# A change to a kernel

A Trainium2 kernel in Tile. Each change is traced through the code before it is run; then its result is given, and at the end why.

## The inputs

From the reference program:

~~~python
D_MODEL = 1024
BATCH = 1
SEQ = 512
DEPTH = 2
N_EVEN = (DEPTH + 1) // 2
N_ODD = DEPTH // 2
HG_HEADS = 4
HG_DK = 128
HG_DV = 128
HG_WIDTH = HG_HEADS * HG_DK
HG_CHUNK = 32
CV_CH = D_MODEL - HG_HEADS * HG_DV
CV_K = 31
IN_COLS = 4 * HG_WIDTH + 2 * CV_CH
POOL_WINDOWS = (2, 4, 8, 16)
POOL_GROUPS = len(POOL_WINDOWS)
POOL_CH = D_MODEL // POOL_GROUPS
MEM_LEN = 256
XA_HEADS = 4
XA_DH = D_MODEL // XA_HEADS
D_FF = -(-(8 * D_MODEL) // (3 * 256)) * 256
ALPHA = (2 * DEPTH) ** 0.25
BETA = (8 * DEPTH) ** -0.25
LN_EPS = 1e-5
RMS_EPS = 1e-6
N_A_LAYERS = DEPTH // 2
N_B_LAYERS = DEPTH - N_A_LAYERS
GLA_HEADS = 4
GLA_KEY_DIM = D_MODEL // 2
GLA_VAL_DIM = D_MODEL
GLA_HK = GLA_KEY_DIM // GLA_HEADS
GLA_HV = GLA_VAL_DIM // GLA_HEADS
GLA_GATE_RANK = 16
GLA_GATE_NORM = 16.0
GLA_CHUNK = 64
A_PROJ = 2 * GLA_KEY_DIM + 2 * GLA_VAL_DIM + GLA_GATE_RANK
SWA_HEAD_DIM = 64
SWA_Q_HEADS = D_MODEL // SWA_HEAD_DIM
SWA_GROUP = 8
SWA_KV_HEADS = SWA_Q_HEADS // SWA_GROUP
def setup_inputs(seed=0):
    out = dict(first_inputs(seed))
    for name, value in second_inputs(seed + 1).items():
        if name != "x":
            out[name + "_2"] = value
    return out
def setup_inputs(seed=0):
    import zlib
    import numpy as np
    out = dict(_drawn_inputs(seed))
    spreads = {}
    factors = {'lb_param': 4.502,
     'mem_ln_g': 8.0,
     'mem_ln_b': 3.469,
     'hg_norm_g': 8.0,
     'cv_b': 5.804,
     'cv_ln_g': 8.0,
     'cv_ln_b': 8.0,
     'pool_scale': 6.3,
     'a_onorm_2': 4.872,
     'kv_norm_2': 8.0,
     'b_sinks_2': 35.172,
     'ln_mlp_2': 3.784,
     'ln_final_2': 7.449}
    for name, (base, spread) in spreads.items():
        noise = np.random.default_rng([zlib.crc32(name.encode()), seed]).standard_normal(out[name].shape)
        drawn = base * np.exp(spread * noise) if base else spread * noise
        out[name] = __import__('jax').numpy.asarray(drawn.astype(out[name].dtype))
    for name, factor in factors.items():
        out[name] = (out[name] * factor).astype(out[name].dtype)
    return out
~~~

## The kernel

This version passes the check below.

~~~python
from contextlib import ExitStack, contextmanager
import numpy as np
import concourse.bass as bass
import concourse.bacc as bacc
import concourse.tile as tile
from concourse import mybir
from concourse.bass_utils import run_bass_kernel_spmd
F32 = mybir.dt.float32
F32R = mybir.dt.float32r
I32 = mybir.dt.int32
AF = mybir.ActivationFunctionType
ALU = mybir.AluOpType
AX = mybir.AxisListType
ALPHA = 4.0 ** 0.25
LN_EPS = 1e-5
RMS_EPS = 1e-6
HG_SCALE_KEYS = 128
D_FF = 2816
IDENT = 0
TRI = 128
REV = 256
POOLR = 384
NCONST = 448
TRI_B = 448
REV_B = 576
NSHAPE = 704
EACH = ((0,), (1,), (2,), (3,))
HALVES = ((0, 1), (2, 3))
BIAS_W = 384
def shape_constants():
    c = np.zeros((128, NSHAPE), np.float32)
    i = np.arange(128)
    c[:, IDENT:IDENT + 128] = np.eye(128)
    for size, tri, rev in ((32, TRI, REV), (64, TRI_B, REV_B)):
        same = (i[:, None] // size) == (i[None, :] // size)
        c[:, tri:tri + 128] = same & (i[:, None] <= i[None, :])
        c[:, rev:rev + 128] = same & (i[:, None] > i[None, :])
    for g, w in enumerate((2, 4, 8, 16)):
        c[:, POOLR + 16 * g:POOLR + 16 * g + 16] = 1.0 / np.minimum(np.arange(1, 17), w)
    return c
def bucket_onehot():
    m = np.arange(BIAS_W)
    dist = 255 - m
    n = np.maximum(dist, 0)
    large = 16 + (np.log(np.maximum(n, 1) / 16) / np.log(128 / 16) * 16).astype(np.int32)
    bucket = np.where(n < 16, n, np.minimum(large, 31)).astype(np.int32)
    valid = (dist >= 0) & (dist < 128)
    c = np.zeros((33, BIAS_W), np.float32)
    c[bucket[valid], m[valid]] = 1.0
    c[32, ~valid] = 1.0
    return c
class Net:
    def __init__(self, tc, a, ctx):
        self.tc, self.nc, self.a = tc, tc.nc, a
        pool = lambda name, bufs, **kw: ctx.enter_context(tc.tile_pool(name=name, bufs=bufs, **kw))
        self.const = pool("const", 1)
        self.wp = pool("wp", 4)
        self.rawp = pool("rawp", 3)
        self.big = pool("big", 16)
        self.work = pool("work", 2)
        self.small = pool("small", 4)
        self.mm = pool("mm", 5, space=bass.MemoryType.PSUM)
        self.aux = pool("aux", 3, space=bass.MemoryType.PSUM)
        self.n = 0
        nc = self.nc
        self.consts = self.const.tile([128, NCONST], F32, name="consts")
        nc.sync.dma_start(self.consts, a["consts"][:, :NCONST])
        self.ident = self.consts[:, IDENT:IDENT + 128]
        self.gains_T = self.const.tile([128, 40], F32, name="gains_T")
        self.half = self.const.tile([128, 8], F32, name="half")
        nc.gpsimd.memset(self.half, -0.5)
        self.r = []
        for t in range(4):
            self.r.append(self.const.tile([128, 1024], F32, name=f"r{t}"))
            nc.sync.dma_start(self.r[t], a["x"][0, t * 128:(t + 1) * 128, :])
            if t == 1:
                self.first = self.chunk(a["ab_w_in"][0], 2560)
    @contextmanager
    def later(self, by):
        p = self.tc.cur_priority
        self.tc.cur_priority = p + by
        yield
        self.tc.cur_priority = p
    def nm(self, s):
        self.n += 1
        return f"{s}_{self.n}"
    def slot(self, shape, dt=F32, name="s"):
        return self.big.tile(shape, dt, tag="big", name=self.nm(name))
    def wt(self, shape, tag, dt=F32, bufs=2):
        return self.work.tile(shape, dt, tag=tag, name=self.nm(tag), bufs=bufs)
    def st(self, shape, tag):
        if len(shape) == 3:
            return self.small.tile(shape, F32, tag="bn", name=self.nm(tag), bufs=4)
        t = self.small.tile([128, 8], F32, tag="st", name=self.nm(tag), bufs=16)
        return t[:, :shape[1]]
    def bank(self, shape):
        return self.mm.tile(shape, F32, tag="mm", name=self.nm("mm"))
    def xbank(self, shape):
        return self.aux.tile(shape, F32, tag="aux", name=self.nm("aux"))
    def bload(self, dst, ap):
        self.nc.sync.dma_start(dst, ap.unsqueeze(0).broadcast_to(list(dst.shape)))
    def bcast(self, ap, tag, width):
        t = self.work.tile([128, width], F32, tag=tag, name=self.nm(tag), bufs=2)
        self.bload(t, ap)
        return t
    def bslot(self, ap):
        t = self.slot([128, 1024], name="gain")
        self.bload(t, ap)
        return t
    def tmp(self):
        return self.wt([128, 512], "tmp", bufs=3)
    def split(self, hi, lo, src):
        self.nc.scalar.activation(hi, src, AF.Copy)
        self.nc.vector.tensor_tensor(lo, src, hi.bitcast(F32), ALU.subtract)
    def chunk(self, W, c0, w=512, k0=0, nk=8, ahead=150, gain=None):
        nc = self.nc
        units = []
        with self.tc.high_priority(offset=ahead):
            for k in range(k0, k0 + nk, 2):
                raw = self.rawp.tile([128, 2, w], F32, tag="raw", name=self.nm("raw"))
                nc.sync.dma_start(
                    raw, W[k * 128:(k + 2) * 128, c0:c0 + w].rearrange("(k p) c -> p k c", p=128))
                u = self.wp.tile([128, 2, 2, w], F32R, tag="w", name=self.nm("w"))
                if gain is None:
                    self.split(u[:, 0], u[:, 1], raw)
                else:
                    for i in range(2):
                        g = gain[:, k + i:k + i + 1]
                        nc.scalar.activation(u[:, 0, i], raw[:, i], AF.Identity, scale=g)
                        nc.vector.scalar_tensor_tensor(u[:, 1, i], raw[:, i], g, u[:, 0, i].bitcast(F32),
                                                       ALU.mult, ALU.subtract)
                units.append(u)
        return units
    def mm3(self, ps, lh, ll, rh, rl, start, stop):
        nc = self.nc
        nc.tensor.matmul(ps, lh, rh, start=start, stop=False)
        nc.tensor.matmul(ps, lh, rl, start=False, stop=False)
        nc.tensor.matmul(ps, ll, rh, start=False, stop=stop)
    def lin_a(self, xT, W, c0, evac, w=512, halves=False, width=512, **kw):
        units = kw.pop("units", None) or self.chunk(W, c0, w, **kw)
        nf = w // 128
        spans = [(0, width // 2), (width // 2, width)] if halves else [(0, width)]
        for t0, t1 in spans:
            ps = [self.bank([128, t1 - t0]) for _ in range(nf)]
            for k in range(8):
                u = units[k // 2]
                xh, xl = xT(k)
                for f in range(nf):
                    sl = slice(f * 128, f * 128 + 128)
                    self.mm3(ps[f], u[:, 0, k % 2, sl], u[:, 1, k % 2, sl],
                             xh[:, t0:t1], xl[:, t0:t1], k == 0, k == 7)
            for f in range(nf):
                evac(f, ps[f], t0, t1)
    def mm_b(self, ps, tiles, xT, units, ks, nk):
        for k in ks:
            u = units[k // 2]
            xh, xl = xT(k)
            for i, t in enumerate(tiles):
                tk = slice(t * 128, t * 128 + 128)
                self.mm3(ps[i], xh[:, tk], xl[:, tk], u[:, 0, k % 2], u[:, 1, k % 2], k == 0, k == nk - 1)
    def lin_b(self, xT, W, c0, evac, w=512, k0=0, nk=8, groups=((0, 1, 2, 3),), **kw):
        units = self.chunk(W, c0, w, k0, nk, **kw)
        for tiles in groups:
            ps = [self.bank([128, w]) for _ in tiles]
            self.mm_b(ps, tiles, xT, units, range(nk), nk)
            for i, t in enumerate(tiles):
                evac(t, ps[i])
    def pair_view(self, hi, lo):
        return lambda k: (hi[k // 4][:, k % 4, :], lo[k // 4][:, k % 4, :])
    def new_xT(self, name="xT", n=2):
        hi = [self.slot([128, 4, 512], F32R, name + "h") for _ in range(n)]
        lo = [self.slot([128, 4, 512], F32R, name + "l") for _ in range(n)]
        return hi, lo
    def transpose4(self, src):
        ps = self.xbank([128, 4, 128])
        for j in range(4):
            self.nc.tensor.transpose(ps[:, j, :], src[:, j * 128:j * 128 + 128], self.ident)
        return ps
    def to_T(self, src, hi, lo, t, half):
        ps = self.transpose4(src)
        tk = slice(t * 128, t * 128 + 128)
        self.split(hi[half][:, :, tk], lo[half][:, :, tk], ps)
    def rstd(self, var, out, eps, scale=None):
        nc = self.nc
        n = out.shape[-1]
        if scale is None:
            nc.gpsimd.tensor_scalar(out, var, eps, None, ALU.add)
        else:
            nc.gpsimd.tensor_scalar(out, var, scale, eps, ALU.mult, ALU.add)
        nc.gpsimd.tensor_tensor(out, out, self.half[:, :n], ALU.pow)
    def ln_stats(self, parts, eps=LN_EPS):
        nc = self.nc
        st = self.st([128, len(parts), 6], "bn")
        for i, p in enumerate(parts):
            nc.vector.bn_stats(st[:, i, :], p)
        mv = self.st([128, 2], "mv")
        nc.vector.bn_aggr(mv, st)
        rs = self.st([128, 1], "rs")
        self.rstd(mv[:, 1:2], rs, eps)
        return mv, rs
    def ln_tile(self, x, g, b, dst=None):
        nc = self.nc
        dst = x if dst is None else dst
        mv, rs = self.ln_stats([x[:, :512], x[:, 512:]])
        nc.vector.scalar_tensor_tensor(dst, x, mv[:, 0:1], g, ALU.subtract, ALU.mult)
        nc.vector.scalar_tensor_tensor(dst, dst, rs[:, 0:1], b, ALU.mult, ALU.add)
    def resid(self, t, ps, c0, first=False):
        r = self.r[t][:, c0:c0 + 512]
        if first:
            self.nc.vector.scalar_tensor_tensor(r, r, ALPHA, ps, ALU.mult, ALU.add)
        else:
            self.nc.vector.tensor_tensor(r, r, ps, ALU.add)
    def hgrn_mixer(self):
        nc, a = self.nc, self.a
        W = a["ab_w_in"][0]
        hi, lo = self.new_xT()
        for t in range(4):
            for half in range(2):
                self.to_T(self.r[t][:, half * 512:half * 512 + 512], hi, lo, t, half)
        xT = self.pair_view(hi, lo)
        pack1 = self.slot([128, 4, 512], name="pack1")
        pack2 = self.slot([128, 4, 512], name="pack2")
        lb, om, hg, cg = (pack1[:, i, :] for i in range(4))
        cb = pack2[:, 2, :]
        cw, cwT = pack2[:, 3, 0:128], pack2[:, 3, 128:256]
        nc.gpsimd.dma_start(cw[0:124, :], a["cv_w"][0, :, 0, :].rearrange("j (c p) -> (j c) p", p=128))
        nc.gpsimd.dma_start(cw[124:128, :], a["cv_b"][0].rearrange("(c p) -> c p", p=128))
        cps = self.xbank([128, 128])
        nc.tensor.transpose(cps, cw, self.ident)
        nc.scalar.activation(cwT, cps, AF.Copy)
        u = self.slot([128, 4, 512], name="u")
        acc = self.slot([128, 4, 512], name="acc")
        def ev_gate(f, ps, t0, t1):
            nc.scalar.activation(u[:, f, t0:t1], ps, AF.Sigmoid)
        def ev_a(f, ps, t0, t1):
            nc.vector.tensor_tensor(u[:, f, t0:t1], u[:, f, t0:t1], ps, ALU.mult)
        self.lin_a(xT, W, 2560, ev_gate, halves=True, units=self.first)
        self.lin_a(xT, W, 2048, ev_a)
        mT = self.mem_T(0)
        lbr = self.slot([128, 3, 512], name="lbr")
        nc.gpsimd.dma_start(lbr, a["lb_param"].unsqueeze(0).broadcast_to([128, 3, 512]))
        nc.vector.tensor_tensor(om, lbr[:, 0], lbr[:, 1], ALU.max)
        nc.vector.tensor_tensor(om, om, lbr[:, 2], ALU.max)
        for i in range(3):
            nc.vector.tensor_tensor(lbr[:, i], lbr[:, i], om, ALU.subtract)
        nc.scalar.activation(lbr, lbr, AF.Exp)
        nc.vector.tensor_tensor(om, lbr[:, 0], lbr[:, 1], ALU.add)
        nc.vector.tensor_tensor(om, om, lbr[:, 2], ALU.add)
        nc.vector.reciprocal(om, om)
        nc.vector.tensor_tensor(lb, lbr[:, 0], om, ALU.mult)
        nc.vector.tensor_scalar(om, lb, -1.0, 1.0, ALU.mult, ALU.add)
        lf = self.slot([128, 4, 512], name="lf")
        kt = self.slot([128, 4, 512], name="kt")
        ke = self.slot([128, 4, 512], name="ke")
        def ev_f(t, ps):
            nc.scalar.activation(lf[:, t], ps, AF.Sigmoid)
            nc.scalar.activation(kt[:, t], ps, AF.Sigmoid, scale=-1.0)
            nc.vector.tensor_tensor(lf[:, t], lf[:, t], om, ALU.mult)
            nc.vector.tensor_tensor(lf[:, t], lf[:, t], lb, ALU.add)
            nc.vector.tensor_tensor(kt[:, t], kt[:, t], om, ALU.mult)
        self.lin_b(xT, W, 512, ev_f)
        v = self.slot([128, 4, 512], name="v")
        self.lin_b(xT, W, 1024, lambda t, ps: nc.scalar.activation(v[:, t], ps, AF.Copy))
        nc.scalar.activation(lf, lf, AF.Ln)
        with self.later(3000):
            self.conv(u, acc, cwT)
        qt = self.slot([128, 4, 512], name="qt")
        dec = pack2[:, 3, 256:320].rearrange("p (t h c) -> p t h c", t=4, h=4)
        for t in range(4):
            self.cums(t, lf[:, t], kt[:, t], ke[:, t], qt[:, t], dec[:, t], TRI, REV, 32)
        self.lin_b(xT, W, 0, lambda t, ps: nc.vector.tensor_tensor(qt[:, t], qt[:, t], ps, ALU.mult))
        self.kv_k(0, mT)
        self.kv_v(0, mT)
        g = self.slot([128, 4, 512], name="g")
        self.bload(hg, a["hg_norm_g"][0])
        def ev_g(t, ps):
            nc.scalar.activation(g[:, t], ps, AF.Silu)
            nc.gpsimd.tensor_tensor(g[:, t], g[:, t], hg, ALU.mult)
        self.masked = [pack2[:, i, :].rearrange("p (h t) -> p h t", h=4) for i in range(2)]
        nc.gpsimd.memset(pack2[:, 0:2, :], 0.0)
        col = lambda x: lambda t, h: x[:, t, h * 128:h * 128 + 128]
        self.recur(qt, kt, ke, col(v), dec, TRI, 32, 128, col(qt))
        self.lin_b(xT, W, 1536, ev_g)
        yh, yl = self.new_xT("yT")
        for t in range(4):
            nc.gpsimd.tensor_tensor(qt[:, t], qt[:, t], g[:, t], ALU.mult)
            self.to_T(qt[:, t, :], yh, yl, t, 0)
        self.bload(cg, a["cv_ln_g"][0])
        self.bload(cb, a["cv_ln_b"][0])
        for t in range(4):
            ps = self.xbank([128, 4, 128])
            for f in range(4):
                nc.tensor.transpose(ps[:, f, :], acc[:, f, t * 128:t * 128 + 128], self.ident)
            pf = ps.rearrange("p a b -> p (a b)")
            mv, rs = self.ln_stats([pf])
            cu = self.tmp()
            nc.vector.scalar_tensor_tensor(cu, pf, mv[:, 0:1], cg, ALU.subtract, ALU.mult)
            nc.vector.scalar_tensor_tensor(cu, cu, rs[:, 0:1], cb, ALU.mult, ALU.add)
            nc.scalar.activation(cu, cu, AF.Silu)
            self.to_T(cu, yh, yl, t, 1)
        lg, lb_ = self.gains("ln_mix", 0)
        yT = self.pair_view(yh, yl)
        Wo = a["ab_w_out"][0]
        self.lin_b(yT, Wo, 0, lambda t, ps: self.resid(t, ps, 0, True))
        self.lin_b(yT, Wo, 512, self.tail(512, True, (lg, lb_), self.next_split()), groups=EACH)
    def gains(self, name, l):
        return self.bcast(self.a[name + "_g"][l], "w4k", 1024), self.bcast(self.a[name + "_b"][l], "w4k", 1024)
    def tail(self, c0, first, norm, nxt):
        def ev(t, ps):
            self.resid(t, ps, c0, first)
            if norm is not None:
                self.ln_tile(self.r[t], *norm)
            nxt(t)
        return ev
    def next_split(self):
        hi, lo = self.hi, self.lo = self.new_xT()
        def nxt(t):
            for half in range(2):
                self.to_T(self.r[t][:, half * 512:half * 512 + 512], hi, lo, t, half)
        return nxt
    def next_raw(self):
        self.xraw = [self.slot([128, 4, 512], name="xraw") for _ in range(2)]
        def nxt(t):
            for half in range(2):
                ps = self.transpose4(self.r[t][:, half * 512:half * 512 + 512])
                self.nc.scalar.activation(self.xraw[half][:, :, t * 128:t * 128 + 128], ps, AF.Copy)
        return nxt
    def rms_scale(self, t):
        ss = self.st([128, 1], "ss1")
        sq = self.zbuf()
        self.nc.scalar.activation(sq, self.r[t], AF.Square, accum_out=ss)
        rs = self.st([128, 1], "rs")
        self.rstd(ss, rs, RMS_EPS, 1.0 / 1024)
        return rs, sq
    def zbuf(self):
        return self.slot([128, 1024], name="z")
    def load_gains(self):
        nc, a = self.nc, self.a
        rows = self.tmp()[:40, :128]
        for i, g in enumerate((a["ln_mix_2"][0], a["ln_mix_2"][1], a["ln_mlp_2"][0], a["ln_mlp_2"][1], a["kv_norm_2"])):
            nc.gpsimd.dma_start(rows[8 * i:8 * i + 8, :], g.rearrange("(k p) -> k p", p=128))
        ps = self.xbank([128, 40])
        nc.tensor.transpose(ps, rows, self.ident[:40, :40])
        nc.scalar.activation(self.gains_T, ps, AF.Copy)
    def gain(self, i):
        return self.gains_T[:, 8 * i:8 * i + 8]
    def next_unit(self):
        hi, lo = self.hi, self.lo = self.new_xT()
        def nxt(t):
            rs, z = self.rms_scale(t)
            self.nc.scalar.activation(z, self.r[t], AF.Identity, scale=rs)
            for half in range(2):
                self.to_T(z[:, half * 512:half * 512 + 512], hi, lo, t, half)
        return nxt
    def next_out(self, g, out):
        def nxt(t):
            rs, z = self.rms_scale(t)
            self.nc.vector.scalar_tensor_tensor(z, self.r[t], rs, g, ALU.mult, ALU.mult)
            self.nc.sync.dma_start(out[0, t * 128:(t + 1) * 128, :], z)
        return nxt
    def conv(self, u, acc, cwT):
        nc = self.nc
        for lag in range(31):
            for f in range(4):
                col = cwT[:, 4 * (30 - lag) + f:4 * (30 - lag) + f + 1]
                bias = cwT[:, 124 + f:125 + f]
                src, dst = u[:, f, :512 - lag], acc[:, f, lag:]
                if lag == 0:
                    (nc.gpsimd if f == 3 else nc.vector).tensor_scalar(dst, src, col, bias, ALU.mult, ALU.add)
                elif f == 3:
                    p = self.wt([128, 512], "conv", bufs=1)[:, lag:]
                    nc.scalar.activation(p, src, AF.Identity, scale=col)
                    nc.gpsimd.tensor_tensor(dst, dst, p, ALU.add)
                else:
                    nc.vector.scalar_tensor_tensor(dst, src, col, dst, ALU.mult, ALU.add)
    def cums(self, t, lf, kt, ke, qt, dec, tri, rev, size, scale=1.0):
        nc = self.nc
        pb = self.xbank([128, 512])
        nc.tensor.matmul(pb, self.consts[:, tri:tri + 128], lf, start=True, stop=True)
        pr = self.xbank([128, 512])
        nc.tensor.matmul(pr, self.consts[:, rev:rev + 128], lf, start=True, stop=True)
        nc.scalar.activation(qt, pb, AF.Exp, scale=scale)
        nc.scalar.activation(ke, pr, AF.Exp, scale=scale)
        nc.vector.tensor_tensor(ke, ke, kt, ALU.mult)
        nc.scalar.activation(lf, pb, AF.Exp, scale=-scale)
        nc.vector.tensor_tensor(kt, kt, lf, ALU.mult)
        pd = self.transpose4(qt)
        nc.vector.tensor_copy(dec, pd[:, :, size - 1::size])
    def recur(self, qt, kt, ke, vh, dec, tri, size, dv, out):
        states = {}
        def intra(t):
            states[t] = self.advance(t, qt, kt, ke, vh, dec, states.get(t - 1), tri, size, dv)
            return states[t]
        self.staged(range(4), intra, lambda t, got: self.readout(t, got, states.get(t - 1), vh, size, dv, out))
    def advance(self, t, qt, kt, ke, vh, dec, before, tri, size, dv):
        nc = self.nc
        nch = 128 // size
        ps = self.transpose4(qt[:, t, :])
        qT = self.tmp().rearrange("p (h t) -> p h t", h=4)
        nc.scalar.activation(qT, ps, AF.Copy)
        ps = self.transpose4(kt[:, t, :])
        kT = self.tmp().rearrange("p (h t) -> p h t", h=4)
        nc.scalar.activation(kT, ps, AF.Copy)
        sc = self.xbank([128, 4, 128])
        for h in range(4):
            nc.tensor.matmul(sc[:, h, :], kT[:, h, :], qT[:, h, :], start=True, stop=True)
        P = self.masked[t % 2]
        mask = self.consts[:, tri:tri + 128].bitcast(I32).unsqueeze(1).broadcast_to([128, 4, 128])
        nc.vector.copy_predicated(P, mask, sc)
        new = self.slot([128, nch, 4, dv], name="S")
        per = 512 // dv
        for c in range(nch):
            rows = slice(c * size, c * size + size)
            for h0 in range(0, 4, per):
                d = self.xbank([128, per, dv])
                for h in range(h0, h0 + per):
                    nc.tensor.matmul(d[:, h - h0, :], ke[rows, t, h * 128:h * 128 + 128], vh(t, h)[rows, :],
                                     start=True, stop=True)
                for h in range(h0, h0 + per):
                    p = new[:, c - 1, h, :] if c else None if before is None else before[0][:, nch - 1, h, :]
                    if p is None:
                        nc.vector.tensor_copy(new[:, c, h, :], d[:, h - h0, :])
                    else:
                        nc.vector.scalar_tensor_tensor(new[:, c, h, :], p, dec[:, t, h, c:c + 1], d[:, h - h0, :],
                                                       ALU.mult, ALU.add)
        return new, qT, P
    def readout(self, t, got, before, vh, size, dv, out):
        nc = self.nc
        nch = 128 // size
        per = 512 // dv
        new, qT, P = got
        if before is None:
            zero = self.wt([128, 512], "conv", bufs=1)[:, :dv]
            nc.gpsimd.memset(zero, 0.0)
        for h0 in range(0, 4, per):
            po = self.bank([128, per, dv])
            for h in range(h0, h0 + per):
                o = po[:, h - h0, :]
                starts = [zero if before is None else before[0][:, nch - 1, h, :]]
                starts += [new[:, c, h, :] for c in range(nch - 1)]
                nc.tensor.matmul(o, P[:, h, :], vh(t, h), start=True, stop=False)
                for c in range(nch):
                    rows = slice(c * size, c * size + size)
                    nc.tensor.matmul(o[rows, :], qT[:, h, rows], starts[c], start=False, stop=True)
            ss = self.st([128, per], "ss")
            sq = self.wt([128, 512], "conv", bufs=1)[:, :dv]
            for h in range(h0, h0 + per):
                nc.scalar.activation(sq, po[:, h - h0, :], AF.Square, accum_out=ss[:, h - h0:h - h0 + 1])
            rs = self.st([128, per], "rso")
            self.rstd(ss, rs, RMS_EPS, 1.0 / dv)
            for h in range(h0, h0 + per):
                nc.scalar.activation(out(t, h), po[:, h - h0, :], AF.Identity, scale=rs[:, h - h0:h - h0 + 1])
    def mem_norm(self):
        nc, a = self.nc, self.a
        g = self.bcast(a["mem_ln_g"], "w4k", 1024)
        b = self.bcast(a["mem_ln_b"], "w4k", 1024)
        m = self.slot([128, 2, 1024], name="mem")
        nc.sync.dma_start(m, a["mem"][0].rearrange("(t p) c -> p t c", p=128))
        memT = self.slot([128, 8, 256], name="memT")
        for t in range(2):
            self.ln_tile(m[:, t, :], g, b)
            for half in range(2):
                ps = self.transpose4(m[:, t, half * 512:half * 512 + 512])
                nc.scalar.activation(memT[:, half * 4:half * 4 + 4, t * 128:t * 128 + 128], ps, AF.Copy)
        nc.sync.dma_start(a["memT"], memT)
        return memT
    def mem_T(self, l):
        nc, a = self.nc, self.a
        if l == 0:
            memT = self.mem_norm()
        else:
            memT = self.slot([128, 8, 256], name="memT")
            nc.sync.dma_start(memT, a["memT"])
        mh = self.slot([128, 8, 256], F32R, "mh")
        ml = self.slot([128, 8, 256], F32R, "ml")
        self.split(mh, ml, memT)
        return lambda k: (mh[:, k, :], ml[:, k, :])
    def kv_k(self, l, mT):
        K = self.K = self.slot([128, 8, 256], name="K")
        for c in range(2):
            self.lin_a(mT, self.a["xa_wk"][l], c * 512, lambda f, ps, t0, t1: self.nc.scalar.activation(
                K[:, c * 4 + f, :], ps, AF.Copy), width=256)
    def kv_v(self, l, mT):
        V = self.V = self.slot([128, 2, 1024], name="V")
        for c in range(2):
            self.lin_b(mT, self.a["xa_wv"][l], c * 512, lambda t, ps: self.nc.scalar.activation(
                V[:, t, c * 512:c * 512 + 512], ps, AF.Copy), groups=((0, 1),))
    def cross(self, l):
        nc, a = self.nc, self.a
        xT = self.pair_view(self.hi, self.lo)
        qh, ql = self.new_xT("q")
        Kh = self.slot([128, 8, 256], F32R, "Kh")
        Kl = self.slot([128, 8, 256], F32R, "Kl")
        Vh = self.slot([128, 2, 1024], F32R, "Vh")
        Vl = self.slot([128, 2, 1024], F32R, "Vl")
        self.split(Kh, Kl, self.K)
        self.split(Vh, Vl, self.V)
        def q_proj(c):
            def ev_q(f, ps, t0, t1):
                self.split(qh[c][:, f, t0:t1], ql[c][:, f, t0:t1], ps)
            self.lin_a(xT, a["xa_wq"][l], c * 512, ev_q, halves=(c == 0))
        def probs(c):
            ph = self.slot([128, 2, 2, 512], F32R, "ph")
            pl = self.slot([128, 2, 2, 512], F32R, "pl")
            def soft(t):
                tk = slice(t * 128, t * 128 + 128)
                sc = self.xbank([128, 2, 256])
                for j in range(2):
                    for d in range(2):
                        self.mm3(sc[:, j, :], qh[c][:, 2 * j + d, tk], ql[c][:, 2 * j + d, tk],
                                 Kh[:, 4 * c + 2 * j + d, :], Kl[:, 4 * c + 2 * j + d, :], d == 0, d == 1)
                mx = self.st([128, 2], "mx")
                nc.vector.reduce_max(mx, sc, axis=AX.X)
                nc.vector.tensor_scalar(mx, mx, -1.0 / 16, None, ALU.mult)
                e = self.tmp().rearrange("p (j m) -> p j m", j=2)
                sm = self.st([128, 2], "sm")
                for j in range(2):
                    nc.scalar.activation(e[:, j, :], sc[:, j, :], AF.Exp, bias=mx[:, j:j + 1], scale=1.0 / 16,
                                         accum_out=sm[:, j:j + 1])
                nc.vector.reciprocal(sm, sm)
                for j in range(2):
                    nc.vector.tensor_scalar(e[:, j, :], e[:, j, :], sm[:, j:j + 1], None, ALU.mult)
                return e
            def turn(t, e):
                tk = slice(t * 128, t * 128 + 128)
                ps = self.transpose4(e.rearrange("p a b -> p (a b)"))
                self.split(ph[:, :, :, tk], pl[:, :, :, tk], ps.rearrange("p (j m) t -> p j m t", j=2))
            self.staged(range(4), soft, turn)
            return ph, pl
        oh, ol = [None] * 2, [None] * 2
        def apply(c, ph, pl):
            oh[c] = self.slot([128, 4, 512], F32R, "oh")
            ol[c] = self.slot([128, 4, 512], F32R, "ol")
            for j in range(2):
                for d in range(2):
                    ps = self.bank([128, 512])
                    col = slice((2 * c + j) * 256 + d * 128, (2 * c + j) * 256 + d * 128 + 128)
                    for mt in range(2):
                        self.mm3(ps, Vh[:, mt, col], Vl[:, mt, col], ph[:, j, mt, :], pl[:, j, mt, :],
                                 mt == 0, mt == 1)
                    self.split(oh[c][:, 2 * j + d, :], ol[c][:, 2 * j + d, :], ps)
        q_proj(0)
        p0 = probs(0)
        q_proj(1)
        p1 = probs(1)
        apply(0, *p0)
        self.out_proj(a["xa_wo"][l], oh, ol, lambda: apply(1, *p1), True, self.gains("ln_xa", l), self.next_split)
    def staged(self, units, first, second):
        prev = None
        for u in units:
            got = first(u)
            if prev is not None:
                second(*prev)
            prev = (u, got)
        second(*prev)
    def out_proj(self, W, oh, ol, between, first, norm, nxt):
        oT = self.pair_view(oh, ol)
        units = self.chunk(W, 0)
        ps = [self.bank([128, 512]) for _ in range(4)]
        self.mm_b(ps, range(4), oT, units, range(4), 8)
        between()
        self.mm_b(ps, range(4), oT, units, range(4, 8), 8)
        for t in range(4):
            self.resid(t, ps[t], 0, first)
        self.lin_b(oT, W, 512, self.tail(512, first, norm, nxt()), groups=EACH)
    def pool_mixer(self):
        nc, a = self.nc, self.a
        ph, pl = self.new_xT("pool")
        sc = self.slot([128, 2, 512], name="psc").rearrange("p a b -> p (a b)")
        self.bload(sc, a["pool_scale"][0])
        for g, w in enumerate((2, 4, 8, 16)):
            x = self.xraw[g // 2][:, 2 * (g % 2):2 * (g % 2) + 2, :]
            buf = self.slot([128, 2, 2, 512], name="win")
            cur, lag, i = x, 1, 0
            while lag < w:
                nxt = buf[:, i]
                nc.gpsimd.tensor_copy(nxt[:, :, :lag], cur[:, :, :lag])
                (nc.vector if g else nc.gpsimd).tensor_tensor(nxt[:, :, lag:], cur[:, :, lag:], cur[:, :, :512 - lag], ALU.add)
                cur, lag, i = nxt, lag * 2, 1 - i
            head = self.tmp()[:, :32].rearrange("p (a b) -> p a b", a=2)
            rec = self.consts[:, POOLR + 16 * g:POOLR + 16 * g + 16].unsqueeze(1).broadcast_to([128, 2, 16])
            nc.gpsimd.tensor_tensor(head, cur[:, :, :16], rec, ALU.mult)
            nc.vector.scalar_tensor_tensor(cur, cur, 1.0 / w, x, ALU.mult, ALU.subtract)
            nc.gpsimd.tensor_tensor(cur[:, :, :16], head, x[:, :, :16], ALU.subtract)
            f = slice(2 * (g % 2), 2 * (g % 2) + 2)
            self.split(ph[g // 2][:, f, :], pl[g // 2][:, f, :], cur)
        mT = self.mT
        units = []
        with self.tc.high_priority(offset=150):
            for g in range(4):
                raw = self.rawp.tile([128, 2, 256], F32, tag="raw", name=self.nm("raw"))
                nc.sync.dma_start(raw, a["pool_w"][0, g].rearrange("(k p) c -> p k c", p=128))
                u = self.wp.tile([128, 2, 2, 256], F32R, tag="w", name=self.nm("w"))
                nc.vector.tensor_tensor(raw, raw, sc[:, g * 256:g * 256 + 256].unsqueeze(1).broadcast_to([128, 2, 256]),
                                        ALU.mult)
                self.split(u[:, 0], u[:, 1], raw)
                units.append(u)
        lg, lb = self.gains("ln_mix", 1)
        ev = self.tail(512, True, (lg, lb), self.next_split())
        for t in range(4):
            tk = slice(t * 128, t * 128 + 128)
            for c in range(2):
                ps = self.bank([128, 2, 256])
                for j in range(2):
                    for k in range(2):
                        u = units[2 * c + j]
                        self.mm3(ps[:, j, :], ph[c][:, 2 * j + k, tk], pl[c][:, 2 * j + k, tk],
                                 u[:, 0, k], u[:, 1, k], k == 0, k == 1)
                y = ps.rearrange("p a b -> p (a b)")
                if c == 0:
                    self.resid(t, y, 0, True)
                else:
                    ev(t, y)
        self.kv_v(1, mT)
    def ffn(self, l, nxt):
        nc, a = self.nc, self.a
        xT = self.pair_view(self.hi, self.lo)
        lg, lb = self.gains("ln_ffn", l)
        first = True
        for b0, bw in ((0, 1024), (1024, 1024), (2048, 768)):
            nch = -(-bw // 512)
            hh, hl = self.new_xT("hid", nch)
            for c in range(nch):
                w = min(512, bw - c * 512)
                sg = self.slot([128, 4, 512], name="sg")
                self.lin_a(xT, a["ffn_wg"][l], b0 + c * 512,
                           lambda f, ps, t0, t1: nc.scalar.activation(sg[:, f, t0:t1], ps, AF.Silu),
                           w=w, halves=(first and c == 0))
                def ev_up(f, ps, t0, t1):
                    s = sg[:, f, t0:t1]
                    nc.vector.tensor_tensor(s, s, ps, ALU.mult)
                    self.split(hh[c][:, f, t0:t1], hl[c][:, f, t0:t1], s)
                self.lin_a(xT, a["ffn_wu"][l], b0 + c * 512, ev_up, w=w)
            hT = self.pair_view(hh, hl)
            last = b0 + bw == D_FF
            kw = dict(k0=b0 // 128, nk=bw // 128)
            f0 = first
            self.lin_b(hT, a["ffn_wd"][l], 0, lambda t, ps: self.resid(t, ps, 0, f0), **kw)
            if last:
                if l == 0:
                    self.mT = self.mem_T(1)
                else:
                    self.gla_prepare()
                self.lin_b(hT, a["ffn_wd"][l], 512, self.tail(512, f0, (lg, lb), nxt()), groups=EACH, **kw)
            else:
                self.lin_b(hT, a["ffn_wd"][l], 512, lambda t, ps: self.resid(t, ps, 512, f0), **kw)
            first = False
    def gla_prepare(self):
        nc, a = self.nc, self.a
        W = a["a_w_in_2"][0]
        nc.gpsimd.dma_start(self.consts[:, TRI:TRI + 256], a["consts"][:, TRI_B:TRI_B + 256])
        pack = self.slot([128, 4, 512], name="pack")
        wg = pack[:32, 2, :]
        glT = pack[:32, 3, :]
        raw = self.rawp.tile([128, 8, 16], F32, tag="raw", name=self.nm("raw"))
        nc.gpsimd.dma_start(raw, W[:, 3072:3088].rearrange("(k p) c -> p k c", p=128))
        wz = self.slot([128, 2, 8, 128], F32R, "wz")
        nc.gpsimd.memset(wz.bitcast(F32), 0.0)
        g0 = self.gain(0).unsqueeze(2).broadcast_to([128, 8, 16])
        nc.vector.tensor_tensor(raw, raw, g0, ALU.mult)
        self.split(wz[:, 0, :, :16], wz[:, 1, :, :16], raw)
        nc.gpsimd.memset(wg, 0.0)
        nc.gpsimd.memset(glT, 1.0)
        nc.gpsimd.dma_start(wg[0:16, :], a["a_w_gk2_2"][0])
        nc.gpsimd.dma_start(wg[16:17, :], a["a_b_gk_2"])
        nc.gpsimd.memset(pack[:, 0:2, :], 0.0)
        self.pre = pack, wg, glT, wz
    def gla(self):
        nc, a = self.nc, self.a
        W = a["a_w_in_2"][0]
        xT = self.pair_view(self.hi, self.lo)
        g0 = self.gain(0)
        pack, wg, glT, wz = self.pre
        for t0 in (0, 256):
            ps = self.bank([128, 256])
            for k in range(8):
                xh, xl = xT(k)
                self.mm3(ps, wz[:, 0, k], wz[:, 1, k], xh[:, t0:t0 + 256], xl[:, t0:t0 + 256], k == 0, k == 7)
            nc.scalar.activation(glT[:16, t0:t0 + 256], ps[:16, :], AF.Copy)
        lf = self.slot([128, 4, 512], name="lf")
        for t in range(4):
            ps = self.xbank([128, 512])
            nc.tensor.matmul(ps, glT[:, t * 128:t * 128 + 128], wg, start=True, stop=True)
            e = self.tmp()
            nc.scalar.activation(e, ps, AF.Abs)
            nc.scalar.activation(e, e, AF.Exp, scale=-1.0)
            nc.scalar.activation(e, e, AF.Ln, bias=1.0)
            nc.vector.scalar_tensor_tensor(lf[:, t], ps, 0.0, e, ALU.min, ALU.subtract)
        kt = self.slot([128, 4, 512], name="kt")
        ke = self.slot([128, 4, 512], name="ke")
        qt = self.slot([128, 4, 512], name="qt")
        dec = self.consts[:, POOLR:POOLR + 32].rearrange("p (t h c) -> p t h c", t=4, h=4)
        self.lin_b(xT, W, gain=g0, c0=512, evac=lambda t, ps: nc.scalar.activation(kt[:, t], ps, AF.Copy), groups=HALVES)
        for t in range(4):
            self.cums(t, lf[:, t], kt[:, t], ke[:, t], qt[:, t], dec[:, t], TRI, REV, 64, scale=1.0 / 16)
        self.lin_b(xT, W, gain=g0, c0=0, evac=lambda t, ps: nc.vector.scalar_tensor_tensor(
            qt[:, t], ps, 128.0 ** -0.5, qt[:, t], ALU.mult, ALU.mult))
        v = [self.slot([128, 4, 512], name="v") for _ in range(2)]
        for c in range(2):
            self.lin_b(xT, W, gain=g0, c0=1024 + 512 * c, evac=lambda t, ps: nc.scalar.activation(v[c][:, t], ps, AF.Copy))
        on = self.bcast(a["a_onorm_2"][0], "w4k", 256)
        self.masked = [pack[:, i, :].rearrange("p (h t) -> p h t", h=4) for i in range(2)]
        vh = lambda t, h: v[h // 2][:, t, (h % 2) * 256:(h % 2) * 256 + 256]
        self.recur(qt, kt, ke, vh, dec, TRI, 64, 256, vh)
        g = [self.slot([128, 4, 512], name="g") for _ in range(2)]
        for c in range(2):
            def ev_g(t, ps):
                nc.scalar.activation(g[c][:, t], ps, AF.Silu)
                gv = g[c][:, t].rearrange("p (h d) -> p h d", h=2)
                nc.gpsimd.tensor_tensor(gv, gv, on.unsqueeze(1).broadcast_to([128, 2, 256]), ALU.mult)
            self.lin_b(xT, W, gain=g0, c0=2048 + 512 * c, evac=ev_g)
        yh, yl = self.new_xT("yT")
        for c in range(2):
            for t in range(4):
                nc.gpsimd.tensor_tensor(v[c][:, t], v[c][:, t], g[c][:, t], ALU.mult)
                self.to_T(v[c][:, t], yh, yl, t, c)
        yT = self.pair_view(yh, yl)
        Wo = a["a_w_out_2"][0]
        self.lin_b(yT, Wo, 0, lambda t, ps: self.resid(t, ps, 0))
        self.lin_b(yT, Wo, 512, self.tail(512, False, None, self.next_unit()), groups=EACH)
    def mlp(self, l, nxt):
        nc, a = self.nc, self.a
        xT = self.pair_view(self.hi, self.lo)
        for b in range(4):
            hh, hl = self.new_xT("hid")
            for c in range(2):
                def ev_up(f, ps, t0, t1):
                    u = self.tmp()[:, :t1 - t0]
                    nc.scalar.activation(u, ps, AF.Relu)
                    nc.vector.tensor_tensor(u, u, u, ALU.mult)
                    self.split(hh[c][:, f, t0:t1], hl[c][:, f, t0:t1], u)
                self.lin_a(xT, a["w_up_2"][l], b * 1024 + c * 512, ev_up, halves=(b == 0 and c == 0),
                           gain=self.gain(2 + l))
            hT = self.pair_view(hh, hl)
            kw = dict(k0=b * 8, nk=8)
            self.lin_b(hT, a["w_down_2"][l], 0, lambda t, ps: self.resid(t, ps, 0), **kw)
            if b == 3:
                self.lin_b(hT, a["w_down_2"][l], 512, self.tail(512, False, None, nxt()), groups=EACH, **kw)
            else:
                self.lin_b(hT, a["w_down_2"][l], 512, lambda t, ps: self.resid(t, ps, 512), **kw)
    def rel_bias(self):
        nc, a = self.nc, self.a
        tab = self.tmp()
        nc.gpsimd.memset(tab[:64, :16], -1e30)
        nc.gpsimd.dma_start(tab[:32, :16], a["rel_table_2"])
        oh = tab[:33, 128:128 + BIAS_W]
        nc.gpsimd.dma_start(oh, a["onehot"])
        ps = self.xbank([16, BIAS_W])
        nc.tensor.matmul(ps, tab[:33, :16], oh, start=True, stop=True)
        rv = self.tmp()[:16, :BIAS_W]
        nc.scalar.activation(rv, ps, AF.Copy)
        nc.gpsimd.dma_start(a["rv"], rv)
        nc.gpsimd.dma_start(a["rep"], a["rv"].unsqueeze(1).broadcast_to([16, 128, BIAS_W]))
    def swa(self):
        nc, a = self.nc, self.a
        xT = self.pair_view(self.hi, self.lo)
        free = self.consts[:, TRI:TRI + 48]
        gk, gq = self.gain(4), self.gain(1)
        sink, nsink = (free[:, i:i + 16].rearrange("p (j e i) -> p j e i", j=2, e=2) for i in (16, 32))
        for j in range(2):
            for e in range(2):
                nc.gpsimd.dma_start(sink[:, j, e, :], a["b_sinks_2"][0, 8 * j + e:8 * j + 8:2].unsqueeze(0).broadcast_to([128, 4]))
        nc.vector.tensor_scalar(nsink, sink, -1.0, None, ALU.mult)
        kd = self.slot([128, 4, 2, 2, 64], name="kd")
        vz = [self.slot([128, 4, 2, 192], F32R, "vz") for _ in range(2)]
        for z in vz:
            nc.gpsimd.memset(z.bitcast(F32), 0.0)
        def ev_kv(t, ps):
            pk = ps[:, 0:128].rearrange("p (j d) -> p j d", j=2)
            for e in range(2):
                nc.scalar.activation(kd[:, t, :, e, :], pk, AF.Copy)
            self.split(vz[0][:, t, :, 64:128], vz[1][:, t, :, 64:128],
                       ps[:, 128:256].rearrange("p (j d) -> p j d", j=2))
        self.lin_b(xT, a["w_kv_2"], 0, ev_kv, w=256, groups=HALVES, gain=gk)
        K = self.slot([128, 2, 2, 512], F32R, "K")
        for j in range(2):
            ps = self.xbank([128, 4, 128])
            for t in range(4):
                nc.tensor.transpose(ps[:, t, :], kd[:, t, j].rearrange("p e d -> p (e d)"), self.ident)
            self.split(K[:, j, 0, :], K[:, j, 1, :], ps.rearrange("p t q -> p (t q)"))
        qh, ql = [None] * 2, [None] * 2
        oh, ol = [None] * 2, [None] * 2
        def q_proj(j):
            qh[j] = self.slot([128, 4, 512], F32R, "qh")
            ql[j] = self.slot([128, 4, 512], F32R, "ql")
            self.lin_a(xT, a["b_w_q_2"][0], 512 * j, lambda f, ps, t0, t1: self.split(
                qh[j][:, f, t0:t1], ql[j][:, f, t0:t1], ps), gain=gq)
        def attend(j):
            bias = self.load_bias(j)
            oh[j] = self.slot([128, 4, 512], F32R, "oh")
            ol[j] = self.slot([128, 4, 512], F32R, "ol")
            self.swa_heads(j, qh[j], ql[j], K, vz, bias, sink, nsink, oh[j], ol[j])
        self.ring = [self.slot([128, 2, 2, 4, 128], F32R, "pT") for _ in range(2)]
        q_proj(0)
        attend(0)
        q_proj(1)
        with self.later(-60):
            attend(1)
        Wo = a["b_w_out_2"][0]
        self.out_proj(Wo, oh, ol, lambda: None, False, None, self.next_unit)
    def load_bias(self, j):
        rep = self.a["rep"]
        bias = self.slot([128, 2, 4, 256], name="bias")
        for e in range(2):
            src = bass.AP(rep.tensor, rep.offset + (8 * j + e) * 128 * BIAS_W + 127,
                          [[BIAS_W - 1, 128], [2 * 128 * BIAS_W, 4], [1, 256]])
            self.nc.gpsimd.dma_start(bias[:, e], src)
        return bias
    def swa_heads(self, j, qh, ql, K, vz, bias, sink, nsink, oh, ol):
        nc = self.nc
        po = {}
        def keys(t):
            k0 = max(t - 1, 0) * 128
            return (k0, 0, 256) if t else (k0, 128, 128)
        def soft(u):
            t, e = u
            tk = slice(t * 128, t * 128 + 128)
            k0, off, n = keys(t)
            rows = slice(64 * e, 64 * e + 64)
            s = self.wt([128, 4, 256], "w4k", bufs=2)
            for i in range(0, 4, 2):
                ps = self.xbank([128, 2, 256])
                for d in range(2):
                    self.mm3(ps[:, d, :], qh[rows, i + d, tk], ql[rows, i + d, tk],
                             K[rows, j, 0, k0:k0 + 256], K[rows, j, 1, k0:k0 + 256], True, True)
                nc.vector.scalar_tensor_tensor(s[:, i:i + 2, :n], ps[:, :, :n], 0.125,
                                               bias[:, e, i:i + 2, off:off + n], ALU.mult, ALU.add)
            mx = self.st([128, 4], "mx4")
            nc.vector.reduce_max(mx, s[:, :, :n], axis=AX.X)
            nc.vector.scalar_tensor_tensor(mx, mx, -1.0, nsink[:, j, e], ALU.mult, ALU.min)
            sm = self.st([128, 4], "sm4")
            for h in range(4):
                nc.scalar.activation(s[:, h, :n], s[:, h, :n], AF.Exp, bias=mx[:, h:h + 1],
                                     accum_out=sm[:, h:h + 1])
            nc.vector.tensor_tensor(mx, mx, sink[:, j, e], ALU.add)
            nc.scalar.activation(mx, mx, AF.Exp)
            nc.vector.tensor_tensor(sm, sm, mx, ALU.add)
            nc.vector.reciprocal(sm, sm)
            for h in range(4):
                nc.vector.tensor_scalar(s[:, h, :n], s[:, h, :n], sm[:, h:h + 1], None, ALU.mult)
            return s
        def apply(u, s):
            t, e = u
            tk = slice(t * 128, t * 128 + 128)
            k0, off, n = keys(t)
            nk = n // 128
            p = self.ring[e]
            for kt in range(nk):
                ps = self.xbank([128, 4, 128])
                for i in range(4):
                    nc.tensor.transpose(ps[:, i, :], s[:, i, kt * 128:kt * 128 + 128], self.ident)
                self.split(p[:, 0, kt], p[:, 1, kt], ps)
            if e == 0:
                po[t] = self.bank([128, 4, 128])
            c = slice(64, 192) if e == 0 else slice(0, 128)
            for kt in range(nk):
                kb = k0 // 128 + kt
                self.mm3(po[t], vz[0][:, kb, j, c], vz[1][:, kb, j, c], p[:, 0, kt], p[:, 1, kt],
                         kt == 0 and e == 0, kt == nk - 1 and e == 1)
            if e == 1:
                self.split(oh[:, :, tk], ol[:, :, tk], po[t])
        self.staged([(t, e) for t in range(4) for e in range(2)], soft, apply)
def body(tc, a, out, stop=None):
    nc = tc.nc
    a = dict(a)
    a["rv"] = nc.dram_tensor("rv", (16, BIAS_W), F32, kind="Internal").ap()
    a["rep"] = nc.dram_tensor("rep", (16, 128, BIAS_W), F32, kind="Internal").ap()
    a["memT"] = nc.dram_tensor("memT", (128, 8, 256), F32, kind="Internal").ap()
    with ExitStack() as ctx:
        net = Net(tc, a, ctx)
        def dump():
            for t in range(4):
                nc.sync.dma_start(out[0, t * 128:(t + 1) * 128, :], net.r[t])
        net.hgrn_mixer()
        if stop == "mix0":
            return dump()
        net.cross(0)
        if stop == "xa0":
            return dump()
        net.ffn(0, net.next_raw)
        if stop == "ffn0":
            return dump()
        net.kv_k(1, net.mT)
        net.load_gains()
        net.pool_mixer()
        if stop == "mix1":
            return dump()
        net.cross(1)
        if stop == "xa1":
            return dump()
        net.ffn(1, net.next_unit)
        if stop == "ffn1":
            return dump()
        net.gla()
        if stop == "gla":
            return dump()
        net.mlp(0, net.next_unit)
        if stop == "mlp0":
            return dump()
        net.rel_bias()
        net.swa()
        if stop == "swa":
            return dump()
        net.mlp(1, lambda: net.next_out(net.bslot(a["ln_final_2"]), out))
_INS = [
    "x", "mem", "lb_param", "mem_ln_g", "mem_ln_b", "ab_w_in", "hg_norm_g", "cv_w", "cv_b", "cv_ln_g", "cv_ln_b",
    "ab_w_out", "pool_w", "pool_scale", "ln_mix_g", "ln_mix_b", "xa_wq", "xa_wk", "xa_wv", "xa_wo", "ln_xa_g",
    "ln_xa_b", "ffn_wg", "ffn_wu", "ffn_wd", "ln_ffn_g", "ln_ffn_b", "a_w_in_2", "a_w_gk2_2", "a_b_gk_2",
    "a_onorm_2", "a_w_out_2", "kv_norm_2", "w_kv_2", "b_w_q_2", "b_sinks_2", "b_w_out_2", "rel_table_2",
    "ln_mix_2", "ln_mlp_2", "w_up_2", "w_down_2", "ln_final_2",
]
def kernel(**inputs):
    nc = bacc.Bacc("TRN2", target_bir_lowering=False, num_devices=1)
    arrays = {name: np.ascontiguousarray(inputs[name]) for name in _INS}
    arrays["consts"] = shape_constants()
    arrays["onehot"] = bucket_onehot()
    aps = {name: nc.dram_tensor(f"in_{name}", v.shape, mybir.dt.from_np(v.dtype), kind="ExternalInput").ap()
           for name, v in arrays.items()}
    out = nc.dram_tensor("out_y", (1, 512, 1024), F32, kind="ExternalOutput").ap()
    with tile.TileContext(nc, schedule_with_timeline_sim=True) as tc:
        body(tc, aps, out)
    r = run_bass_kernel_spmd(nc, [{f"in_{name}": v for name, v in arrays.items()}], core_ids=[0])
    return r.results[0]["out_y"]
~~~

## The check

Each version is built for the chip and then run in the instruction-level simulator with its race detector on. The run must end, and the outputs must be finite and agree with the reference within bounds. A version can fail by a data race, a semaphore race, a deadlock, NaN or inf, wrong values, a read of memory that it has not written, or a refusal by the build. The simulator fills memory that was never written with NaN and refuses most reads of bytes that still belong to an earlier tile. Tile gives a tile its slot at its first write; tiles of one tag take their slots in the order in which the code first writes them, while other ready work may be reordered; a deadlock over slots is found when the kernel is built.

## Change 1, to the kernel above

~~~diff
--- before.py
+++ after.py
@@ -388,10 +388,11 @@
         nc.vector.tensor_copy(dec, pd[:, :, size - 1::size])
     def recur(self, qt, kt, ke, vh, dec, tri, size, dv, out):
         states = {}
+        po = self.bank([128, 512 // dv, dv])
         def intra(t):
             states[t] = self.advance(t, qt, kt, ke, vh, dec, states.get(t - 1), tri, size, dv)
             return states[t]
-        self.staged(range(4), intra, lambda t, got: self.readout(t, got, states.get(t - 1), vh, size, dv, out))
+        self.staged(range(4), intra, lambda t, got: self.readout(t, got, states.get(t - 1), vh, size, dv, out, po))
     def advance(self, t, qt, kt, ke, vh, dec, before, tri, size, dv):
         nc = self.nc
         nch = 128 // size
@@ -424,7 +425,7 @@
                         nc.vector.scalar_tensor_tensor(new[:, c, h, :], p, dec[:, t, h, c:c + 1], d[:, h - h0, :],
                                                        ALU.mult, ALU.add)
         return new, qT, P
-    def readout(self, t, got, before, vh, size, dv, out):
+    def readout(self, t, got, before, vh, size, dv, out, po):
         nc = self.nc
         nch = 128 // size
         per = 512 // dv
@@ -433,7 +434,6 @@
             zero = self.wt([128, 512], "conv", bufs=1)[:, :dv]
             nc.gpsimd.memset(zero, 0.0)
         for h0 in range(0, 4, per):
-            po = self.bank([128, per, dv])
             for h in range(h0, h0 + per):
                 o = po[:, h - h0, :]
                 starts = [zero if before is None else before[0][:, nch - 1, h, :]]
@@ -808,7 +808,7 @@
         return bias
     def swa_heads(self, j, qh, ql, K, vz, bias, sink, nsink, oh, ol):
         nc = self.nc
-        po = {}
+        po = self.bank([128, 4, 128])
         def keys(t):
             k0 = max(t - 1, 0) * 128
             return (k0, 0, 256) if t else (k0, 128, 128)
@@ -850,15 +850,13 @@
                 for i in range(4):
                     nc.tensor.transpose(ps[:, i, :], s[:, i, kt * 128:kt * 128 + 128], self.ident)
                 self.split(p[:, 0, kt], p[:, 1, kt], ps)
-            if e == 0:
-                po[t] = self.bank([128, 4, 128])
             c = slice(64, 192) if e == 0 else slice(0, 128)
             for kt in range(nk):
                 kb = k0 // 128 + kt
-                self.mm3(po[t], vz[0][:, kb, j, c], vz[1][:, kb, j, c], p[:, 0, kt], p[:, 1, kt],
+                self.mm3(po, vz[0][:, kb, j, c], vz[1][:, kb, j, c], p[:, 0, kt], p[:, 1, kt],
                          kt == 0 and e == 0, kt == nk - 1 and e == 1)
             if e == 1:
-                self.split(oh[:, :, tk], ol[:, :, tk], po[t])
+                self.split(oh[:, :, tk], ol[:, :, tk], po)
         self.staged([(t, e) for t in range(4) for e in range(2)], soft, apply)
 def body(tc, a, out, stop=None):
     nc = tc.nc
~~~

### Trace

1. The diff, hunk by hunk.
 - `recur`: one `po = self.bank([128, 512 // dv, dv])` (pool `mm`, tag "mm", 5 buffers) is created before the chunk loop and passed to `readout`.
 - `readout` signature: gains the `po` argument.
 - `readout` body: the per-`h0` `po = self.bank([128, per, dv])` is removed, so every `h0` group of every `t` now writes the same tile.
 - `swa_heads`: `po = {}` becomes one `self.bank([128, 4, 128])`.
 - `apply`: the per-`t` bank is removed; `mm3` and the final `split` use the single `po`.

2. Shapes. For the `hgrn_mixer` call dv = 128, so `po` is [128, 4, 128] fp32, 2048 bytes per partition, one bank. For the `gla` call dv = 256, so `po` is [128, 2, 256], again 2048 bytes. `per = 512 // dv` is 4 and 2, so `po[:, h - h0, :]` indexes 0..3 or 0..1, within bounds. In `swa_heads` the shape equals the old one. All shapes close.

3. Slot order on tag "mm". Does creating `po` early take a slot early? A slot comes at the first write, which is the `P` matmul of `readout(0)`. Between the `tile()` call and that write, `advance` uses only `self.xbank` (tag "aux"). The later `lin_b` calls need 4 banks, and 4 + 1 = 5 fits. In `swa_heads`, no other `self.bank` call stands between `po` and its first write. No trouble arises on this tag.

4. `has_written` over the reused bank. Each head issues `nc.tensor.matmul(o, P[:, h, :], vh(t, h), start=True, stop=False)` and then the per-chunk accumulations with `start=False` before the next head starts. The Trainium skill's PSUM page states that a `first_mm` matmul clears bits over the bank and the quadrants written, not data. The earlier heads' groups are already finished, so their sums survive. Reuse at the next `h0` or `t` starts with `start=True` and overwrites. In `swa_heads`, `kt == 0 and e == 0` starts and `e == 1` ends; the order of `staged` gives (0,0), (0,1), (1,0), up to (3,1), so `split(..., po)` for t stands in the code before the start for t+1. The values are right if every reuse waits for its reads.

5. Races and bank collisions. Can a matmul of the next group run while ScalarE still reads `po`? Tile records a write-after-read dependency on the tile and serialises two engines on the same bank of one tensor. So a reusing matmul waits for the earlier `activation` reads. This closes the race question, and it creates new edges: the matmuls of group n+1 depend on the Square and Identity reads of group n.

6. Do the new edges meet another resource held in the opposite direction? `readout` has two users of tag "conv", which has one buffer:
 `zero = self.wt([128, 512], "conv", bufs=1)[:, :dv]` with `nc.gpsimd.memset(zero, 0.0)`, when `before is None`;
 `sq = self.wt([128, 512], "conv", bufs=1)[:, :dv]`, inside the `h0` loop.
 `zero` is read by `starts[0]` for every head at t = 0. `sq` cannot take the slot until the last reader of `zero` is done.

7. `hgrn_mixer`, t = 0, dv = 128, per = 4: `range(0, 4, 4)` gives h0 = 0 only. The matmuls for h = 0, 1, 2, 3 all read `zero`, none depends on `sq`, and all precede the first Square. After them `zero` is released, and `sq` takes the slot. At t = 1 `before` is `states[0]`, so no `zero` is created. The matmul of t = 1 into `po[:, 0, :]` waits for the t = 0 Identity reads, which need `rs` from `rstd` (tag "st", 16 buffers). Middle trip t = 2 and last trip t = 3 are the same. The "S" tiles in tag "big" are freed after the next readout, with no reader depending on later work. This call completes.

8. `gla`, t = 0, dv = 256, per = 2: `range(0, 4, 2)` gives h0 = 0 and 2.
 - memset writes `zero`, which takes the only "conv" slot.
 - h0 = 0: matmuls h = 0 and h = 1 write `po[:, 0, :]` and `po[:, 1, :]`, with c = 0 reading `zero`.
 - `ss`, then `sq` is created. Its first write is `nc.scalar.activation(sq, po[:, h - h0, :], AF.Square, accum_out=...)` at h = 0. It needs the "conv" slot.
 - h0 = 2: matmuls h = 2 and h = 3. `before is None` still holds, so `starts[0]` is `zero` and both read it at c = 0. `zero` is released only after the h = 3 read.
 Waits: Square(h=0) waits for the release of `zero`, which waits for matmul(h=2, c=0) and matmul(h=3, c=0).

9. Could those two matmuls run ahead of the Square? Before the change they wrote a fresh bank, and their other operands (`P`, `vh(t, 2)` and `vh(t, 3)` from `v[1]`, `qT`) did not depend on the h0 = 0 evacuation, which writes `v[0]` only. TensorE work could therefore run ahead and release `zero`. Now matmul(h=2) writes `po[:, 0, :]`, the bytes Square(h=0) and Identity(h=0) read earlier in the code. By step 5 it waits for Square(h=0). The cycle is closed:
 Square(h=0) → "conv" slot → release of `zero` → matmul(h=2, c=0) → `start=True` matmul(h=2) into `po[:, 0, :]` → Square(h=0).

10. Does anything break the cycle? A second buffer would, but both `wt` calls pass `bufs=1`. Reordering does not help, because every edge is a data or slot dependency. A different slot for `sq` is excluded by the shared tag. At t = 0 `states.get(-1)` is None, so `zero` is always in use. The cycle is certain on every schedule, and being over a slot it is found when the kernel is built.

11. The remaining place, `swa_heads`. Does its single `po` form a similar cycle? `apply` for (t+1, 0) waits for `split(oh[:, :, tk], ol[:, :, tk], po)`, whose two instructions write existing slots `oh` and `ol`. They need no new slot held by a later matmul. Each `s` in tag "w4k" (2 buffers) is released by transposes into `xbank`, which do not depend on `po`; the `xbank` tiles are freed by `split` into `self.ring`. `p` for e = 0 at t+1 waits for the `mm3` reads at t, which come earlier. This place is sound.

12. Weighing. Values, bank size and bit state hold, and the `swa_heads` part holds. The `gla` call has a certain cycle between the one-buffer "conv" tag, whose `zero` lives across both `h0` groups, and the shared `po`. The build should stop with a slot deadlock before any value is computed.

Verdict before the run: it deadlocks (chance of passing: 3 in 100).

### Result

The version deadlocked.

~~~text
DeadlockException: Deadlock detected!
Tile conv_1356_10869 (needed by I-10870, InstActivation from kernel.py::448) is waiting for a slot of tag 'conv' of pool 'work' (bufs=1); all of that tag's slots are held by conv_1354_10860.
Tile tmp_1364_10904 (needed by I-10905, InstActivation from kernel.py::404) is waiting for a slot of tag 'tmp' of pool 'work' (bufs=3); all of that tag's slots are held by tmp_1335_10783, tmp_1345_10824, tmp_1362_10897.
Tile mm_1421_11230 (needed by I-11234, InstMatmult from kernel.py::136) is waiting for a slot of tag 'mm' of pool 'mm' (bufs=5); all of that tag's slots are held by mm_1333_10777, mm_1409_11094, mm_1410_11095, mm_1411_11096, mm_1412_11097.
Tile w_1438_11408 (needed by I-11409, InstActivation from kernel.py::113) is waiting for a slot of tag 'w' of pool 'wp' (bufs=4); all of that tag's slots are held by w_1414_11204, w_1416_11211, w_1418_11218, w_1420_11225.
Tile raw_1443_11421 (needed by I-11422, InstDMACopy from kernel.py::121) is waiting for a slot of tag 'raw' of pool 'rawp' (bufs=3); all of that tag's slots are held by raw_1437_11406, raw_1439_11411, raw_1441_11416.
If the tiles on a line above must be live at the same time, raise bufs= for their tag or give some of them another tag.
  line 918, in kernel: with tile.TileContext(nc, schedule_with_timeline_sim=True) as tc:
~~~

## Trying a fix

Steps 8 to 10 found it: conv_1354_10860 is `zero`, conv_1356_10869 is the first `sq`, and I-10870 is its Square. The tmp, mm, w and raw lines likely follow from it. One `zero` per `h0` group ends its life before that group's `sq`, without extra space.

~~~diff
--- before.py
+++ after.py
@@ -431,8 +431,8 @@
         per = 512 // dv
         new, qT, P = got
-        if before is None:
-            zero = self.wt([128, 512], "conv", bufs=1)[:, :dv]
-            nc.gpsimd.memset(zero, 0.0)
         for h0 in range(0, 4, per):
+            if before is None:
+                zero = self.wt([128, 512], "conv", bufs=1)[:, :dv]
+                nc.gpsimd.memset(zero, 0.0)
             for h in range(h0, h0 + per):
                 o = po[:, h - h0, :]
~~~

At t = 0 the one "conv" slot now passes through `zero`, `sq`, `zero`, `sq`, and each tile's readers stand before the next tile's first write. The shared `po` follows the same order, so no wait points forward. Space is unchanged. The "mm" tag holds `po` and at most four projection banks, which fits its five buffers. The remaining risk is a second slot fault that the first one hid, which looks small. Chance of passing: 91 in 100.

The patched version passed the check.

The run confirms that the slot cycle is gone and that no second fault lay behind it; the patched version was not run on a chip. The patch cures the fault and keeps the shared `po`. It gives up one `zero` for both groups: at t = 0 in `gla` a second memset waits for the first `sq` to be released. The `sq` line is another place to mend, since nothing reads what its Square writes there; this is untested.

## Why change 1 failed

A slot is freed only after its tile's last use. If a tag has one slot, a first write that must precede that use can therefore never take it. Before the change, `po = self.bank([128, per, dv])` gave h0 = 2 its own bank, so the last reads of `zero` could finish without waiting for the first Square.

On a chip. The build stops while the instructions are being ordered, so no program exists and nothing reaches a chip.

The trace in hindsight. The forecast was right. Steps 8 and 9 decided it and hold. The message also agrees with step 3: the shared `po` and four other tiles fill the five "mm" slots, and the next one waits. Step 7's finding that `hgrn_mixer` completes is settled by the patched version: with `per` = 4 its loop runs once, so `zero` and `sq` take the "conv" slot there in the same order as in the failing version. Step 11's finding that `swa_heads` is sound is settled by it too, since it keeps the shared `po` there. One reason given in step 11 is false at t = 0: the `split` there makes the first writes of `oh` and `ol`, so it takes their slots rather than writing existing ones.

To carry over. When a PSUM tile made afresh in each group is replaced by one shared tile, list every tile that is read across the groups, and check whether an earlier group's evacuation must make the first write of another tile of that tag while such tiles hold all of the tag's slots. With one buffer, a single such tile is enough.
